# A change to a kernel

A Trainium2 kernel in Tile. Each change is traced through the code before it is run; then its result is given, and at the end why.

## The inputs

From the reference program:

~~~python
D_MODEL = 1024
BATCH = 1
SEQ = 512
DEPTH = 2
CTX_LEN = 256
GRID_W = 64
EPS = 1e-6
N_MOD = 9
D_FF = 2816
FNET_GROUPS = 4
FNET_GROUP_DIM = 128
FNET_DIM = FNET_GROUPS * FNET_GROUP_DIM
NA_HEADS = 8
NA_HEAD_DIM = 64
NA_DIM = NA_HEADS * NA_HEAD_DIM
NA_KH = 8
NA_KW = 16
AB_IN_DIM = FNET_DIM + 3 * NA_DIM
AB_OUT_DIM = FNET_DIM + NA_DIM
MLA_HEADS = 8
MLA_NOPE = 128
MLA_ROPE = 64
MLA_V = 128
MLA_Q_RANK = 384
MLA_KV_RANK = 128
MLA_IN_DIM = MLA_Q_RANK + MLA_KV_RANK + MLA_ROPE
ROPE_BASE = 10000.0
Q_BLOCK = 128
N_EVEN = (DEPTH + 1) // 2
N_ODD = DEPTH // 2
kernel_name = "hybrid_fnet_natten_mla_macaron_dit"
_drawn_inputs = setup_inputs
def setup_inputs(seed: int = 0) -> dict:
    key = jax.random.key(seed)
    ks = jax.random.split(key, 24)
    f32 = jnp.float32
    def nrm(k, shape, std):
        return jax.random.normal(k, shape, f32) * std
    return {
        "x": nrm(ks[0], (BATCH, SEQ, D_MODEL), 1.0),
        "c": nrm(ks[1], (BATCH, D_MODEL), 1.0),
        "ctx": nrm(ks[2], (BATCH, CTX_LEN, D_MODEL), 1.0),
        "c_ctx": nrm(ks[3], (D_MODEL,), 1.0),
        "ada_w": nrm(ks[4], (DEPTH, D_MODEL, N_MOD * D_MODEL), 0.5 * D_MODEL ** -0.5),
        "ada_b": nrm(ks[5], (DEPTH, N_MOD * D_MODEL), 0.02),
        "norm_g": 1.0 + nrm(ks[6], (DEPTH, 3, D_MODEL), 0.02),
        "ffn_w_gate": nrm(ks[7], (DEPTH, 2, D_MODEL, D_FF), D_MODEL ** -0.5),
        "ffn_w_up": nrm(ks[8], (DEPTH, 2, D_MODEL, D_FF), D_MODEL ** -0.5),
        "ffn_w_down": nrm(ks[9], (DEPTH, 2, D_FF, D_MODEL), D_FF ** -0.5),
        "ab_w_in": nrm(ks[10], (N_EVEN, D_MODEL, AB_IN_DIM), D_MODEL ** -0.5),
        "ab_rpb": nrm(ks[11], (N_EVEN, NA_HEADS, 2 * NA_KH - 1, 2 * NA_KW - 1), 0.1),
        "ab_w_out": nrm(ks[12], (N_EVEN, AB_OUT_DIM, D_MODEL), AB_OUT_DIM ** -0.5),
        "mla_w_in": nrm(ks[13], (N_ODD, D_MODEL, MLA_IN_DIM), D_MODEL ** -0.5),
        "mla_g_q": 1.0 + nrm(ks[14], (N_ODD, MLA_Q_RANK), 0.02),
        "mla_g_kv": 1.0 + nrm(ks[15], (N_ODD, MLA_KV_RANK), 0.02),
        "mla_w_uq": nrm(ks[16], (N_ODD, MLA_Q_RANK, MLA_HEADS * (MLA_NOPE + MLA_ROPE)), MLA_Q_RANK ** -0.5),
        "mla_w_uk": nrm(ks[17], (N_ODD, MLA_KV_RANK, MLA_HEADS * MLA_NOPE), MLA_KV_RANK ** -0.5),
        "mla_w_uv": nrm(ks[18], (N_ODD, MLA_KV_RANK, MLA_HEADS * MLA_V), MLA_KV_RANK ** -0.5),
        "mla_w_o": nrm(ks[19], (N_ODD, MLA_HEADS * MLA_V, D_MODEL), (MLA_HEADS * MLA_V) ** -0.5),
        "final_g": 1.0 + nrm(ks[20], (D_MODEL,), 0.02),
    }
def setup_inputs(seed=0):
    import zlib
    import numpy as np
    out = dict(_drawn_inputs(seed))
    spreads = {}
    factors = {'ctx': 2.76,
     'norm_g': 8.0,
     'ab_rpb': 8.0,
     'mla_g_q': 8.0,
     'mla_g_kv': 8.0,
     'final_g': 2.956}
    for name, (base, spread) in spreads.items():
        noise = np.random.default_rng([zlib.crc32(name.encode()), seed]).standard_normal(out[name].shape)
        drawn = base * np.exp(spread * noise) if base else spread * noise
        out[name] = __import__('jax').numpy.asarray(drawn.astype(out[name].dtype))
    for name, factor in factors.items():
        out[name] = (out[name] * factor).astype(out[name].dtype)
    return out
~~~

## The kernel

This version passes the check below. Parts that the changes do not touch are left out, as marked.

~~~python
from contextlib import ExitStack, contextmanager
import numpy as np
import concourse.bass as bass
import concourse.tile as tile
from concourse import mybir
from concourse.masks import make_identity
F32 = mybir.dt.float32
F32R = mybir.dt.float32r
AF = mybir.ActivationFunctionType
ALU = mybir.AluOpType
AX = mybir.AxisListType
P = 128
D = 1024
KD = D // P
SEQ = 512
CTX = 256
T = SEQ + CTX
FF = 2816
NF = FF // P
EPS = 1e-6
NEG = -1e30
LAT = (0, SEQ, 0)
CTXG = (SEQ, CTX, 1)
BOTH = (LAT, CTXG)
HALVES = ((0, 256, 0), (256, 256, 0))
NH = 260
NC = 130
def _program(tc, A, stages=None):
    nc = tc.nc
    es = ExitStack()
    PS = bass.MemoryType.PSUM
    def pool(name, bufs, stack=es, **kw):
        return stack.enter_context(tc.tile_pool(name=name, bufs=bufs, **kw))
    const = pool("const", 1)
    w32p = pool("w32p", 6)
    wp = pool("wp", 8)
# ... lines 37 to 40 left out
    def psum_scope(**tags):
        with ExitStack() as st:
            old = dict(psum)
            for tag, bufs in tags.items():
                psum[tag] = pool("ps_" + tag, bufs, st, space=PS)
            yield
            psum.clear()
            psum.update(old)
    def bgt():
        return psum["bg"].tile([P, 1024], F32, name="bg")
    def smt(tag="sm"):
        return psum[tag].tile([P, 512], F32, name=tag)
    ident = const.tile([P, P], F32, name="ident")
    make_identity(nc, ident)
    ones = const.tile([P, P], F32, name="ones")
    nc.vector.memset(ones, 1.0)
    eps = const.tile([P, 1], F32, name="eps")
    nc.vector.memset(eps, EPS)
    def cload(name, shape):
        t = const.tile(shape, F32, name="c_" + name)
        nc.scalar.dma_start(t, A[name])
        return t
# ... lines 63 to 68 left out
    sc = const.tile([P, KD, 2], F32, name="sc")
    nc.scalar.activation(sc, cond, AF.Silu)
    def make_sel(p):
        sel = p.tile([P, KD, 4, 32], F32R, name="sel")
        nc.vector.memset(sel.bitcast(F32), 0.0)
        for q in range(4):
            nc.scalar.copy(sel[:, :, q, 0:2], sc)
            nc.vector.tensor_tensor(sel[:, :, q, 2:4], sc, sel[:, :, q, 0:2].bitcast(F32), op=ALU.subtract)
        return sel
    onesel = const.tile([P, 2, 4, 32], F32R, name="onesel")
# ... lines 79 to 82 left out
    for k in range(KD):
        xk.append(const.tile([P, T], F32, name=f"x{k}"))
    def xload(k, g):
        sl = slice(g[0], g[0] + g[1])
        nc.sync.dma_start(xk[k][:, sl], A["xT"][k][:, sl])
    mod = [[const.tile([P, KD, 2], F32, name=f"mod{l}_{m}") for m in range(9)] for l in range(2)]
    amul = [[const.tile([P, KD, 2], F32, name=f"am{l}_{j}") for j in range(3)] for l in range(2)]
    def split(hi, lo, src, eng=None):
        nc.scalar.copy(hi, src)
        (eng or nc.vector).tensor_tensor(lo, src, hi.bitcast(F32), op=ALU.subtract)
    def wsplit(src, cols=512):
        hi = wp.tile([P, 512], F32R, name="whi")
        lo = wp.tile([P, 512], F32R, name="wlo")
        split(hi[:, :cols], lo[:, :cols], src)
        return hi, lo
    def wraw(src, ring=None):
        w = (ring or w32p).tile([P, 512], F32, name="w32")
        w = w[:, :src.shape[-1]]
        nc.sync.dma_start(w, src)
        return w
    def wload(src, ring=None):
        cols = src.shape[-1]
        out = []
        for c in range(0, cols, 512):
            n = min(512, cols - c)
            out.append(wsplit(wraw(src[:, c:c + n], ring), n))
        return out
    def wcols(w, c0, n=P):
        t, o = divmod(c0, 512)
        return [z[:, o:o + n] for z in w[t]]
    def mod_done(l, m):
        j, kind = divmod(m, 3)
        if kind == 1:
            nc.vector.scalar_tensor_tensor(amul[l][j], mod[l][m], 1.0, ng[:, 3 * l + j],
                                           op0=ALU.add, op1=ALU.mult)
        if kind == 2 and j != 1:
            nc.vector.tensor_scalar(mod[l][m], mod[l][m], 0.5, None, op0=ALU.mult)
    def mod_spread(l, m, ps, ncol, tpool, half=None):
        cols = 1024 if half is None else 512
        k0 = 4 * (half or 0)
        ks = slice(k0, k0 + cols // P)
        t = tpool.tile([P, cols], F32, name="gt", bufs=1)
# ... lines 125 to 135 left out
    def gemv_first(sel, tpool, ring):
        for m in (1, 0):
            ps = bgt()
            for k in range(KD):
                w = wload(A["ada_w"][0, k * P:(k + 1) * P, m * D:(m + 1) * D], ring=ring)
                xload(k, LAT if m == 1 else CTXG)
                st_ = sel[:, k].rearrange("p a b -> p (a b)")
                for half in range(2):
                    c = slice(half * 512, (half + 1) * 512)
                    nc.tensor.matmul(ps[:, c], st_, w[half][0], start=(k == 0), stop=False)
                    nc.tensor.matmul(ps[:, c], st_, w[half][1], start=False, stop=(k == KD - 1))
            mod_spread(0, m, ps, 4, tpool)
    def graw(src, p):
        w = p.tile([P, 512], F32, name="gw", bufs=2)
        nc.sync.dma_start(w, src)
        return w
    def gemv(l, m, acc_pool):
        for half in range(2):
            cols = slice(m * D + half * 512, m * D + (half + 1) * 512)
            acc = [acc_pool.tile([P, 512], F32, name=f"gacc{v}", bufs=1) for v in range(2)]
            for k in range(KD):
                w = graw(A["ada_w"][l, k * P:(k + 1) * P, cols], acc_pool)
                for v in range(2):
                    if k == 0:
                        nc.vector.tensor_scalar(acc[v], w, sc[:, k, v:v + 1], None, op0=ALU.mult)
                    else:
                        nc.vector.scalar_tensor_tensor(acc[v], w, sc[:, k, v:v + 1], acc[v],
                                                       op0=ALU.mult, op1=ALU.add)
                if k < KD - 1:
                    yield
            ps = smt("nr")
            for v in range(2):
                hi, lo = wsplit(acc[v])
                st_ = onesel[:, v].rearrange("p a b -> p (a b)")
                nc.tensor.matmul(ps, st_, hi, start=(v == 0), stop=False)
                nc.tensor.matmul(ps, st_, lo, start=False, stop=(v == 1))
            mod_spread(l, m, ps, 2, acc_pool, half)
            yield
    def gemv_pe(l, m, acc_pool, sel):
        for half in range(2):
            cols = slice(m * D + half * 512, m * D + (half + 1) * 512)
            ps = smt("nr")
            for k in range(KD):
                hi, lo = wsplit(graw(A["ada_w"][l, k * P:(k + 1) * P, cols], acc_pool))
                st_ = sel[:, k].rearrange("p a b -> p (a b)")
                nc.tensor.matmul(ps, st_, hi, start=(k == 0), stop=False)
                nc.tensor.matmul(ps, st_, lo, start=False, stop=(k == KD - 1))
                if k < KD - 1:
                    yield
            mod_spread(l, m, ps, 4, acc_pool, half)
            yield
    def rms_rows(srcs, n, dim, np_, adder=None, tag="sm"):
        adder = adder or nc.vector
        acc = np_.tile([P, 512], F32, name="acc", bufs=2)
        for i, s in enumerate(srcs):
            if i == 0:
                nc.scalar.activation(acc[:, :n], s, AF.Square)
            else:
                sq = np_.tile([P, 512], F32, name="sq", bufs=2)
# ... lines 195 to 200 left out
        st = tiny.tile([P, 12], F32, name="st")
# ... lines 202 to 209 left out
        dg = np_.tile([P, 512], F32, name="dg", bufs=1)
# ... lines 211 to 215 left out
    def norm(l, j, groups, hh, hl, np_):
        a = amul[l][j]
        sh = mod[l][3 * j]
        def one(t0, n, v, tag):
            with tc.high_priority(offset=400):
                pb = rms_rows([xk[k][:, t0:t0 + n] for k in range(KD)], n, D, np_, nc.gpsimd, tag)
            for k in range(KD):
                s = slice(t0, t0 + n)
                tmp = np_.tile([P, 512], F32, name="tmp", bufs=2)
                nc.vector.scalar_tensor_tensor(tmp[:, :n], xk[k][:, s], a[:, k, v:v + 1], pb[:, :n],
                                               op0=ALU.mult, op1=ALU.mult)
                hi, lo = hx(hh, k, t0, n), hx(hl, k, t0, n)
                nc.scalar.activation(hi, tmp[:, :n], AF.Identity, bias=sh[:, k, v:v + 1])
                nc.vector.scalar_tensor_tensor(lo, tmp[:, :n], sh[:, k, v:v + 1], hi.bitcast(F32),
                                               op0=ALU.add, op1=ALU.subtract)
        for i, (t0, n, v) in enumerate(groups):
            one(t0, n, v, "sm" if i else "nr")
    def mm3(out, whi, wlo, xhi, xlo, first=True, last=True, more=False):
        nc.tensor.matmul(out, whi, xhi, start=first, stop=False, skip_group_check=more)
        nc.tensor.matmul(out, whi, xlo, start=False, stop=False, skip_group_check=more)
        nc.tensor.matmul(out, wlo, xhi, start=False, stop=last, skip_group_check=more)
    def proj(outs, wts, hh, hl, groups, group_major=False):
        both = list(zip(outs, wts))
        if group_major:
            order = [(k, groups[0], b) for k in range(KD) for b in both]
            order += [(k, g, b) for g in groups[1:] for b in both for k in range(KD)]
        else:
            order = [(k, g, b) for k in range(KD) for g in groups for b in both]
        for k, (t0, n, v), (ps, w) in order:
            mm3(ps[:, t0:t0 + n], *wcols(w, k * P), hx(hh, k, t0, n), hx(hl, k, t0, n),
                k == 0, k == KD - 1)
    def down(acts, wts, gate, groups, ds=range(KD)):
        na = len(acts)
        for d in ds:
            pd = [smt() for _ in groups]
            for p, (t0, n, v) in zip(pd, groups):
                s = slice(t0, t0 + n)
                for i in range(na):
                    mm3(p[:, :n], *wcols(wts[i], d * P), acts[i][0][:, s], acts[i][1][:, s],
                        i == 0, i == na - 1)
                nc.vector.scalar_tensor_tensor(xk[d][:, s], p[:, :n], gate[:, d, v:v + 1], xk[d][:, s],
                                               op0=ALU.mult, op1=ALU.add)
    def hpool(stack):
        hp = [pool(f"hp{g}", 1, stack) for g in range(2)]
        out = []
        for z in "hl":
            out.append([[hp[g].tile([P, n], F32R, name=f"h{z}{g}{k}") for k in range(KD)]
                        for g, n in enumerate((SEQ, CTX))])
        return out
    def hx(h, k, t0, n):
        return h[0][k][:, t0:t0 + n] if t0 < SEQ else h[1][k][:, t0 - SEQ:t0 - SEQ + n]
    def wnorm(l, j, groups, nh, hp, cp, np_):
        a = amul[l][j]
        sh = mod[l][3 * j]
        B = {nm: ([hp.tile([P, nh], F32R, name=f"{nm}h{k}") for k in range(4)], [None] * 4)
             for nm in ("B11", "B21", "B22", "T1", "T2", "T3", "T4")}
        raw = {}
        def stage(name, k, kk, c0, c1, t0, v, pb, o=0):
            if (name, k) not in raw:
                raw[name, k] = (cp.tile([P, nh], F32, name="c") if name == "B21" else
                                hp.tile([P, nh], F32, name=f"r{name}{k}"))
            dst = raw[name, k][:, o:o + c1 - c0]
            nc.vector.scalar_tensor_tensor(dst, xk[kk][:, c0:c1], a[:, kk, v:v + 1], pb[:, c0 - t0:c1 - t0],
                                           op0=ALU.mult, op1=ALU.mult)
            nc.scalar.activation(dst, dst, AF.Identity, bias=sh[:, kk, v:v + 1])
        def block(name, k, src, home=None):
            tag = f"r{home}{k}" if home else f"{name}l{k}"
            B[name][1][k] = hp.tile([P, nh], F32R, name=f"{name}l{k}", tag=tag)
            split(B[name][0][k], B[name][1][k], raw[src, k])
        def sub(eng, k, dst, x, y):
            eng.tensor_tensor(raw[dst, k], raw[x, k], raw[y, k], op=ALU.subtract)
        def rms(t0, n, v, tag):
            with tc.high_priority(offset=400):
                return rms_rows([xk[k][:, t0:t0 + n] for k in range(KD)], n, D, np_, nc.gpsimd, tag)
        (t0, n, v), (t1, n1, v1) = groups
        pb = rms(t0, n, v, "nr")
        for h, nm in enumerate(("B11", "B21")):
            for k in range(4):
                stage(nm, k, 4 * h + k, 0, nh, 0, v, pb)
                block(nm, k, nm)
        if n > nh:
            for h, nm in enumerate(("B12", "B22")):
                for k in range(4):
                    stage(nm, k, 4 * h + k, nh, n, 0, v, pb)
        pb = rms(t1, n1, v1, "sm")
        for k in range(4):
            stage("B12", k, k, t1, t1 + n1, t1, v1, pb, t1 - nh)
            stage("B22", k, 4 + k, t1, t1 + n1, t1, v1, pb, t1 - nh)
            block("B22", k, "B22")
            sub(nc.vector, k, "B11", "B12", "B11")
            sub(nc.gpsimd, k, "B12", "B22", "B12")
            sub(nc.vector, k, "B22", "B22", "B11")
            block("T1", k, "B11")
        for k in range(4):
            sub(nc.gpsimd, k, "B21", "B21", "B22")
        for k in range(4):
            block("T2", k, "B22", "B11")
        for k in range(4):
            block("T3", k, "B12", "B22")
        for k in range(4):
            block("T4", k, "B21", "B12")
        return B
    def ffn(l, s, groups, parts, mods=(), first=False):
        n_all = sum(g[1] for g in groups)
        nh = n_all // 2
        np2 = NF // 2
        wi = 2 * l + s
        gate = mod[l][6 * s + 2]
        halves = (slice(0, nh), slice(nh, 2 * nh))
        with ExitStack() as st:
            if first:
                with ExitStack() as s0:
                    gemv_first(make_sel(pool("selp", 1, s0)), pool("g0", 1, s0), pool("ring", 14, s0))
            ap = pool("ap", 4, st, side="right")
            hp = pool("hp", 1, st)
            sp = pool("sp", 2, st)
            cp = pool("cp", 8, st)
            with ExitStack() as s0:
                B = wnorm(l, 2 * s, parts, nh, hp, cp, pool("np", 1, s0, side="right"))
            gs = ExitStack()
            if first:
                sel = make_sel(pool("selp", 1, gs, side="right"))
            gp = [pool("gp", 1, gs, side="right")]
            acts = {}
            def steps():
                if first:
                    yield from gemv_pe(l, 2, gp[0], sel)
                    gs.close()
                    gp[0] = pool("gp", 1, gs, side="right")
                for (l_, m_) in mods:
                    yield from gemv(l_, m_, gp[0])
            pump = steps()
            total = 2 * KD * (len(mods) + first)
            rate = total / (14.0 * (np2 - 2))
            done = [0.0]
            live = []
            def tick(n=1.0):
                if not live:
                    return
                done[0] += n * rate
                while done[0] >= 1:
                    next(pump, None)
                    done[0] -= 1
            class Mat:
                def __init__(self, kind, j, mate=None):
                    self.kind, self.j, self.mate = kind, j, mate
                    a11, a12 = self.load(0)
                    self.src = {1: a11, 2: a12, 3: a12, 6: a11}
                    self.xy = bgt()
                    self.X, self.Y = self.xy[:, 0:nh], self.xy[:, 512:512 + nh]
                    self.c, self.val, self.did = {}, {}, set()
                def load(self, i):
                    src = A["ffn_gu"][wi, self.kind, 2 * self.j + i]
                    return [wraw(src[:, t * 512:(t + 1) * 512]) for t in range(2)]
                def sums(self):
                    a21, a22 = self.load(1)
                    s1 = sp.tile([P, 512], F32, name="s")
                    nc.gpsimd.tensor_tensor(s1, a21, a22, op=ALU.add)
                    nc.gpsimd.tensor_tensor(a21, self.src[1], a21, op=ALU.subtract)
                    self.src.update({4: a22, 5: s1, 7: a21})
                def ctile(self):
                    return cp.tile([P, nh], F32, name="c")
                def product(self, p):
                    if p == 5:
                        self.sums()
                    w = [wsplit(self.src[p])]
                    if p == 5:
                        nc.gpsimd.tensor_tensor(self.src[6], self.src[5], self.src[6], op=ALU.subtract)
                    if {2, 5} <= self.did | {p} and p in (2, 5):
                        nc.gpsimd.tensor_tensor(self.src[3], self.src[3], self.src[6], op=ALU.subtract)
                    if p == 2:
                        self.Z = smt()[:, 0:nh]
                    out = {1: self.X, 5: self.Y, 2: self.Z if p == 2 else None, 6: self.X, 3: self.Y,
                           7: self.X, 4: self.X}[p]
                    hh, hl = B[{1: "B11", 2: "B21", 3: "B22", 4: "T4", 5: "T1", 6: "T2", 7: "T3"}[p]]
                    for k in range(4):
                        mm3(out, *wcols(w, k * P), hh[k], hl[k], k == 0 and p in (1, 2, 5), k == 3, p in (3, 4, 6, 7))
                    self.did.add(p)
                    if p in (1, 5, 6):
                        self.c[p] = self.ctile()
                        nc.scalar.copy(self.c[p], out)
                    if p == 2:
                        self.combine(0, 1, self.Z)
                    if p in (3, 6) and {3, 6} <= self.did:
                        self.combine(1, 6, self.Y)
                    if p == 7:
                        self.combine(3, 5, self.X)
                    if p == 4:
                        self.ready(2, self.X)
                    tick()
                def combine(self, q, p, ps):
                    nc.vector.tensor_tensor(self.c[p], ps, self.c[p], op=ALU.add)
                    self.ready(q, self.c[p])
                def ready(self, q, v):
                    if self.kind == 0:
                        g = v if q != 2 else self.ctile()
                        nc.scalar.activation(g, v, AF.Silu)
                        self.val[q] = g
                        return
                    i = 2 * self.j + q // 2
                    if i not in acts:
                        acts[i] = (ap.tile([P, T], F32R, name="ah"), ap.tile([P, T], F32R, name="al"))
                    ah, al = [t[:, halves[q % 2]] for t in acts[i]]
                    a32 = self.mate.val[q]
                    nc.vector.tensor_tensor(a32, a32, v, op=ALU.mult)
                    split(ah, al, a32)
            def dw(fs):
                out = [[] for _ in fs]
                for t in range(2):
                    for o, i in zip(out, fs):
                        o.append(wsplit(wraw(A["ffn_d"][wi, i][:, t * 512:(t + 1) * 512])))
                return out
            def D_(fs):
                down([acts[i] for i in fs], dw(fs), gate, groups)
                for i in fs:
                    del acts[i]
            g = Mat(0, 0)
            u = Mat(1, 0, g)
            for ps in ((1, 2), (5, 6, 3), (7,), (4,)):
                for m in (g, u):
                    for p in ps:
                        m.product(p)
            prev = None
            live.append(1)
            for j in range(1, np2):
                g = Mat(0, j)
                g.product(1)
                if prev:
                    prev.product(4)
                g.product(5)
                for p in (2, 6, 3, 7):
                    g.product(p)
                u = Mat(1, j, g)
                u.product(1)
                g.product(4)
                if j % 2 == 0 and j < np2 - 1:
                    D_(range(2 * j - 4, 2 * j))
                for p in (5, 2, 6, 3, 7):
                    u.product(p)
                prev = u
            for _ in pump:
                pass
            gs.close()
            fs = list(range(2 * (np2 - 3), NF))
            D_(fs[:2])
            u.product(4)
            ws = dw(fs[2:])
            for g_ in parts:
                down([acts[i] for i in fs[2:]], ws, gate, (g_,))
    def fnet():
        dq = [[dram.tile([P, T], F32, name=f"dq{c}_{i}") for i in range(2)] for c in range(4)]
        dk = [[dram.tile([P, T], F32, name=f"dk{c}_{i}") for i in range(2)] for c in range(4)]
        st = ExitStack()
        ap = pool("ap", 4, st, side="right")
        vst = ExitStack()
        a_acts = []
        with ExitStack() as s1:
            np_ = pool("np", 1, s1)
            hh, hl = hpool(s1)
            norm(0, 1, BOTH, hh, hl, np_)
            with ExitStack() as s2:
                tb = pool("tb", 1, s2)
                ft = pool("ft", 1, s2)
                qp = pool("qp", 1, s2)
                cdh = tb.tile([P, 256], F32R, name="cdh")
                cdl = tb.tile([P, 256], F32R, name="cdl")
                cnh = tb.tile([P, 4, 2, NH], F32R, name="cnh")
                cnl = tb.tile([P, 4, 2, NH], F32R, name="cnl")
                cch = tb.tile([P, 2, 2, NC], F32R, name="cch")
                ccl = tb.tile([P, 2, 2, NC], F32R, name="ccl")
                def tload(hi, lo, src):
                    cols = src.shape[-1]
                    for c in range(0, cols, 416):
                        z = slice(c, min(c + 416, cols))
                        split(hi[:, z], lo[:, z], wraw(src[:, z]), nc.gpsimd)
                def tables():
                    tload(cdh, cdl, A["t_cd"])
                    tload(cnh.rearrange("p t a b -> p (t a b)"), cnl.rearrange("p t a b -> p (t a b)"), A["t_cn"])
                    tload(cch.rearrange("p t a b -> p (t a b)"), ccl.rearrange("p t a b -> p (t a b)"), A["t_cc"])
                def project(cs, group_major=False):
                    w = [wload(A["ab_in"][c]) for c in cs]
                    p = [bgt() for _ in cs]
                    proj(p, w, hh, hl, BOTH, group_major)
                    return p
                def qk(c, which, pq=None):
                    if pq is None:
                        pq, = project([4 + 4 * which + c])
                    qh = qp.tile([P, T], F32R, name="qh")
                    ql = qp.tile([P, T], F32R, name="ql")
                    if which == 0:
                        nc.scalar.activation(qh, pq[:, :T], AF.Copy, scale=0.125)
                        nc.vector.scalar_tensor_tensor(ql, pq[:, :T], 0.125, qh.bitcast(F32),
                                                       op0=ALU.mult, op1=ALU.subtract)
                        for i, t in enumerate((qh, ql)):
                            tb_ = t.bitcast(F32)
                            nc.gpsimd.dma_start(dq[c][i][:, 0:384], tb_[:, 64:448])
                            nc.gpsimd.dma_start(dq[c][i][:, 384:448], tb_[:, 0:64])
                            nc.gpsimd.dma_start(dq[c][i][:, 448:768], tb_[:, 448:768])
                    else:
                        split(qh, ql, pq[:, :T])
                        for i, t in enumerate((qh, ql)):
                            nc.gpsimd.dma_start(dk[c][i], t.bitcast(F32))
                def fourier(pu):
                    uh = ft.tile([P, T], F32R, name="uh")
                    ul = ft.tile([P, T], F32R, name="ul")
                    split(uh, ul, pu[:, :T])
                    ah = ap.tile([P, T], F32R, name="ah")
                    al = ap.tile([P, T], F32R, name="al")
                    for (base, nt, ch, cl, m, half) in ((0, 4, cnh, cnl, NH, 260), (SEQ, 2, cch, ccl, NC, 129)):
                        abh = ft.tile([P, 1024], F32R, name="abh")
                        abl = ft.tile([P, 1024], F32R, name="abl")
                        for t2 in range(nt // 2):
                            pab = smt()
                            for i in range(2):
                                tt = 2 * t2 + i
                                ts_ = slice(base + tt * P, base + (tt + 1) * P)
                                mm3(pab[:, i * 256:(i + 1) * 256], uh[:, ts_], ul[:, ts_], cdh, cdl)
                            o = slice(t2 * 512, (t2 + 1) * 512)
                            split(abh[:, o], abl[:, o], pab)
                        pq = [smt() for _ in range(2)]
                        for z in (1, 0):
                            for tt in range(nt):
                                cs = slice(tt * 256 + z * P, tt * 256 + (z + 1) * P)
                                mm3(pq[z][:, 0:m], abh[:, cs], abl[:, cs], ch[:, tt, z, :], cl[:, tt, z, :],
                                    tt == 0, tt == nt - 1)
                        qs = np_.tile([P, 512], F32, name="tmp", bufs=2)
                        nc.scalar.copy(qs[:, :m], pq[1][:, 0:m])
                        n = nt * P
                        a32 = np_.tile([P, 512], F32, name="sq", bufs=2)
                        nc.vector.tensor_tensor(a32[:, 0:half], pq[0][:, 0:half], qs[:, 0:half], op=ALU.subtract)
                        rv = slice(259, 7, -1) if base == 0 else slice(127, 0, -1)
                        nc.vector.tensor_tensor(a32[:, half:n], pq[0][:, rv], qs[:, rv], op=ALU.add)
                        split(ah[:, base:base + n], al[:, base:base + n], a32[:, :n])
                    a_acts.append((ah, al))
                for g in range(4):
                    pq = None
                    if g == 0:
                        pu, pq = project([0, 4], True)
                        tables()
                    else:
                        pu, = project([g])
                    fourier(pu)
                    qk(g, 0, pq)
                    qk(g, 1)
            vp = pool("vp", 1, vst, side="right")
            V = vp.tile([P, 6, 8, P], F32R, name="V")
            for half in range(2):
                wv = [wload(A["ab_v"][half, kk]) for kk in range(2)]
                for tp2 in range(3):
                    pv = smt()
                    for e in range(2):
                        tt = 2 * tp2 + e
                        for k in range(KD):
                            mm3(pv[:, e * 256:(e + 1) * 256], hx(hh, k, tt * P, P), hx(hl, k, tt * P, P),
                                *wcols(wv[k // 4], (k % 4) * 256, 256), k == 0, k == KD - 1)
                    for e in range(2):
                        tt = 2 * tp2 + e
                        src = pv[:, e * 256:(e + 1) * 256].rearrange("p (h d) -> p h d", d=64)
                        hs = slice(4 * half, 4 * half + 4)
                        split(V[:, tt, hs, 0:64], V[:, tt, hs, 64:128], src)
        return st, ap, a_acts, vst, V, dq, dk
    def na(state):
        st, ap, a_acts, vst, V, dq, dk = state
        gate = mod[0][5]
        with ExitStack() as s3:
            kp = pool("kp", 3, s3)
            np2 = pool("np2", 3, s3)
            pp = pool("pp", 2, s3)
            op = pool("op", 1, s3)
            lo_h, hi_h = slice(0, 64), slice(64, 128)
            def stacks(c, e):
                hs = slice(64 * e, 64 * e + 64)
                q = kp.tile([P, T], F32R, name="qs")
                qb = q.bitcast(F32)
                nc.sync.dma_start(qb[hs], dq[c][0][hs])
                nc.sync.dma_start(qb[hi_h if e == 0 else lo_h], dq[c][1][hs])
                kt = kp.tile([P, T], F32R, name="kd")
                kb = kt.bitcast(F32)
                nc.sync.dma_start(kb[lo_h], dk[c][0][hs])
                nc.sync.dma_start(kb[hi_h], dk[c][0][hs])
                return q, kt
            def head(h, qs, qr, kd, kl, dst, o32):
                bt = np2.tile([P, 2, 256], F32, name="bt", bufs=2)
                nc.sync.dma_start(bt, A["na_bias"][h])
                pTh = pp.tile([P, 4, 512], F32R, name="pTh")
                pTl = pp.tile([P, 4, 512], F32R, name="pTl")
                kdc = kd[:, 0:SEQ].rearrange("p (c b) -> p c b", b=P)
                klc = kl[:, 0:SEQ].rearrange("p (c b) -> p c b", b=P)
                for b in range(4):
                    cs = slice(b, b + 2) if b < 3 else slice(0, 4, 3)
                    bs = slice(b * P, (b + 1) * P)
                    ps = smt("ss")
# ... lines 608 to 611 left out
                    s = np2.tile([P, 256], F32, name="s")
                    bias = bt[:, 0 if b < 3 else 1, :]
                    if b == 1:
                        nc.vector.tensor_tensor(s.rearrange("p (a b) -> p a b", b=P)[:, ::-1, :],
                                                ps[:, 0:256].rearrange("p (a b) -> p a b", b=P),
                                                bias.rearrange("p (a b) -> p a b", b=P), op=ALU.add)
                    else:
                        nc.vector.tensor_tensor(s, ps[:, 0:256], bias, op=ALU.add)
                    t = tiny.tile([P, 8], F32, name="t8")
# ... lines 621 to 623 left out
                    p = np2.tile([P, 512], F32, name="p")
# ... lines 625 to 629 left out
                    dg = np2.tile([P, P], F32, name="dg")
# ... lines 631 to 642 left out
                t = tiny.tile([P, 8], F32, name="t8")
                nc.vector.tensor_reduce(t[:, 0:2], ps.rearrange("p (b k) -> p b k", b=2), op=ALU.max, axis=AX.X,
                                        negate=True)
                p = np2.tile([P, 512], F32, name="p")
# ... lines 647 to 652 left out
                for b in range(2):
                    dg = np2.tile([P, P], F32, name="dg")
# ... lines 655 to 658 left out
                ch = pp.tile([P, 512], F32R, name="ch", bufs=1)
                cl = pp.tile([P, 512], F32R, name="cl", bufs=1)
# ... lines 661 to 664 left out
                for pt_ in (pTh, pTl):
                    ptv = pt_.rearrange("p s (a b) -> p s a b", b=P)
                    seq.append((pov[:, 0:4:3, :], V[:, 0, h, :], ptv[:, 0, 0:4:3, :]))
                    seq.append((po[:, 0:256], V[:, 1, h, :], pt_[:, 1, 0:256]))
                    seq.append((po[:, 128:384], V[:, 2, h, :], pt_[:, 0, 128:384]))
                    seq.append((po[:, 256:512], V[:, 3, h, :], pt_[:, 1, 256:512]))
                for i, (o, lh, rh) in enumerate(seq):
                    nc.tensor.matmul(o, lh, rh, start=(i == 0), stop=(i == len(seq) - 1))
                ot = op.tile([P, 512], F32, name="ot")
                nc.scalar.copy(ot[dst], po[64:128, :])
# ... lines 675 to 677 left out
                for c in range(2):
                    for i, pt_ in enumerate((ch, cl)):
                        nc.tensor.matmul(po[:, 0:256], V[:, 4 + c, h, :], pt_[:, c * 256:(c + 1) * 256],
                                         start=(c == 0 and i == 0), stop=(c == 1 and i == 1))
                ot = op.tile([P, 512], F32, name="ot")
                nc.scalar.copy(ot[dst, 0:256], po[64:128, 0:256])
                nc.vector.tensor_tensor(o32[dst, SEQ:T], po[0:64, 0:256], ot[dst, 0:256], op=ALU.add)
            def na_pair(c):
                kl = kp.tile([P, T], F32R, name="kl", bufs=2)
                o32 = op.tile([P, T], F32, name="o32")
                for e in range(2):
                    q, kt = stacks(c, e)
                    if e == 0:
                        nc.sync.dma_start(kl.bitcast(F32), dk[c][1])
                    hs = slice(64 * e, 64 * e + 64)
                    head(2 * c + e, q, hs, kt, kl, hs, o32)
                return o32
            def oact(o32):
                ah = ap.tile([P, T], F32R, name="ah")
                al = ap.tile([P, T], F32R, name="al")
                split(ah, al, o32)
                return ah, al
            def dwt(f0):
                return [wload(A["ab_out"][f0 + i]) for i in range(2)]
            o = na_pair(0)
            down(a_acts[0:2], dwt(0), gate, BOTH)
            b0 = oact(o)
            o = na_pair(1)
            down(a_acts[2:4], dwt(2), gate, BOTH)
            b1 = oact(o)
            b2 = oact(na_pair(2))
            o = na_pair(3)
            w01 = dwt(4)
            down([b0, b1], w01, gate, (LAT,))
            b3 = oact(o)
            w23 = dwt(6)
            down([b2, b3], w23, gate, (LAT,))
            down([b0, b1], w01, gate, (CTXG,))
            down([b2, b3], w23, gate, (CTXG,))
        vst.close()
        st.close()
    def mla():
        gate = mod[1][5]
        scale = 192.0 ** -0.5
        lo_h, hi_h = slice(0, 64), slice(64, 128)
        with ExitStack() as st:
            ap = pool("ap", 3, st, side="right")
            cp = pool("cp", 1, st, side="right")
            kvh = cp.tile([P, T], F32R, name="kvh")
            kvl = cp.tile([P, T], F32R, name="kvl")
            krh = cp.tile([P, T], F32R, name="krh")
            krl = cp.tile([P, T], F32R, name="krl")
            cth = cp.tile([P, 6, P], F32R, name="cth")
            ctl = cp.tile([P, 6, P], F32R, name="ctl")
            sq_ = ExitStack()
            rp_ = pool("rcp", 1, sq_, side="right")
            cqh = [rp_.tile([P, SEQ], F32R, name=f"cqh{i}") for i in range(3)]
            cql = [rp_.tile([P, SEQ], F32R, name=f"cql{i}") for i in range(3)]
            cos = rp_.tile([P, SEQ], F32, name="cos")
            sin = rp_.tile([P, SEQ], F32, name="sin")
            nc.scalar.dma_start(cos, A["t_cos"])
            nc.scalar.dma_start(sin, A["t_sin"])
            def rope(dst, src, tp):
                shf = tp.tile([P, SEQ], F32, name="shf", bufs=1)
                nc.vector.stream_shuffle(shf, src, [*range(16, 32), *range(16)])
                nc.vector.tensor_tensor(shf, shf, sin, op=ALU.mult)
                nc.vector.tensor_tensor(dst, src, cos, op=ALU.mult)
                nc.vector.tensor_tensor(dst, dst, shf, op=ALU.add)
            with ExitStack() as s1:
# ... lines 747 to 750 left out
                def zproj(cs, grps):
                    w = [wload(A["mla_in"][c]) for c in cs]
                    p = [bgt() for _ in cs]
                    proj(p, w, hh, hl, grps)
                    return p
                p = zproj([0, 1], (LAT,))
                zq = [zp.tile([P, SEQ], F32, name=f"zq{i}") for i in range(3)]
# ... lines 758 to 761 left out
                for i in range(3):
                    tmp = np_.tile([P, 512], F32, name="tmp", bufs=2)
# ... lines 764 to 766 left out
                kv32 = zp.tile([P, T], F32, name="kv32")
                nc.scalar.copy(kv32, pkv[:, :T])
                pr, = zproj([4], BOTH)
                zr = zp.tile([P, T], F32, name="zr")
# ... lines 771 to 777 left out
                kr32 = zp.tile([P, SEQ], F32, name="kr32")
# ... lines 779 to 789 left out
            with ExitStack() as s2:
                qp = pool("qp", 1, s2)
                def queries(c):
# ... lines 793 to 800 left out
                    qnh = qp.tile([P, 1024], F32R, name="qnh")
                    qnl = qp.tile([P, 1024], F32R, name="qnl")
# ... lines 803 to 808 left out
                    zr_ = qp.tile([P, SEQ], F32, name="zr_")
                    nc.scalar.copy(zr_, pr_)
                    r32 = qp.tile([P, SEQ], F32, name="r32")
                    rope(r32, zr_, qp)
                    qre = qa.tile([P, SEQ], F32R, name=f"qre{c}")
                    qro = qa.tile([P, SEQ], F32R, name=f"qro{c}")
# ... lines 815 to 818 left out
                    qph = qa.tile([P, 1024], F32R, name=f"qph{c}")
                    qpl = qa.tile([P, 1024], F32R, name=f"qpl{c}")
                    for e in range(2):
# ... lines 822 to 824 left out
                        split(qph[:, es_], qpl[:, es_], pqp)
                    qall.append((qph, qpl, qre, qro))
                for c in range(4):
                    queries(c)
            sq_.close()
            pp = pool("pp", 2, st)
            def attend(c):
                w = wraw(A["mla_ukv"][c][:, 256:512])
                uvh = up.tile([P, 256], F32R, name="uvh")
                uvl = up.tile([P, 256], F32R, name="uvl")
# ... lines 835 to 837 left out
                for e in range(2):
                    qr = hi_h if e else lo_h
                    qs = qro if e else qre
                    ah = ap.tile([P, SEQ], F32R, name="ah")
                    al = ap.tile([P, SEQ], F32R, name="al")
                    for hb in range(2):
                        pTh = pp.tile([P, 6, 256], F32R, name="pTh")
                        pTl = pp.tile([P, 6, 256], F32R, name="pTl")
                        for b2 in range(2):
# ... lines 847 to 859 left out
                            t = tiny.tile([P, 8], F32, name="t8")
                            nc.vector.tensor_reduce(t[:, 0:1], ps[:, :T], op=ALU.max, axis=AX.X)
                            nc.vector.tensor_scalar(t[:, 1:2], t[:, 0:1], -scale, None, op0=ALU.mult)
                            p = bp.tile([P, T], F32, name="p")
# ... lines 864 to 866 left out
                            dg = bp.tile([P, P], F32, name="dg")
# ... lines 868 to 879 left out
                        oh = bp.tile([P, 256], F32R, name="oh")
                        ol = bp.tile([P, 256], F32R, name="ol")
# ... lines 882 to 886 left out
                        split(ah[:, hs], al[:, hs], pv[:, 0:256])
                    out.append((ah, al))
                return out
            for c in range(4):
                acts = attend(c)
                wts = [wload(A["mla_o"][2 * c + i]) for i in range(2)]
                if c < 3:
                    down(acts, wts, gate, (LAT,))
                else:
                    for hv in HALVES:
                        down(acts, wts, gate, (hv,))
    def final():
        with ExitStack() as st:
            np_ = pool("np", 1, st)
            fp = pool("fp", 4, st)
            for (t0, n, v) in HALVES:
                sl = slice(t0, t0 + n)
                pb = rms_rows([xk[k][:, sl] for k in range(KD)], n, D, np_, nc.gpsimd, "sm" if t0 else "nr")
                for k in range(KD):
                    o = fp.tile([P, 512], F32, name="o")
                    nc.vector.scalar_tensor_tensor(o[:, :n], xk[k][:, sl], fg[:, k:k + 1], pb[:, :n],
                                                   op0=ALU.mult, op1=ALU.mult)
                    nc.sync.dma_start(A["out"][k][:, sl], o[:, :n])
    if stages and stages[0] != "f0":
        for k in range(KD):
            xload(k, LAT)
# ... lines 913 to 922 left out
    with psum_scope(**main):
        if "f0" in todo:
            ffn(0, 0, BOTH, BOTH, [(0, m) for m in range(3, 9)], first=True)
        if "m0" in todo:
            state = fnet()
    if "m0" in todo:
        with psum_scope(sm=2, ss=3, tps=2, po=1):
# ... lines 930 to 941 left out
def _perm(a):
    return a.reshape(8, 64, -1).transpose(1, 0, 2).reshape(512, -1)
# ... lines 944 to 970 left out
def _na_bias(rpb):
# ... lines 972 to 974 left out
    for tb in range(2):
        if tb == 0:
            qc = 8 + i // 8
            kc = ki // 8
            start = qc - 8
        else:
            qc = np.where(i < 64, i // 8, 56 + (i - 64) // 8)
            kc = np.where(ki < 128, ki // 8, 48 + (ki - 128) // 8)
# ... lines 983 to 989 left out
def _colunits(w):
    r, c = w.shape
    return w.reshape(r // P, P, c // P, P).transpose(2, 1, 0, 3).reshape(c // P, P, r)
def _layout(i):
    A = {}
# ... lines 995 to 1006 left out
    A["ffn_gu"] = np.stack([np.stack([_colunits(f[n][l, s]) for n in ("ffn_w_gate", "ffn_w_up")])
                            for l in range(2) for s in range(2)])
    A["ffn_d"] = f["ffn_w_down"].reshape(4, NF, P, D)
    w = f["ab_w_in"][0]
    A["ab_in"] = _colunits(w[:, :1536])
# ... lines 1012 to 1027 left out
def kernel(**inputs):
    import concourse.bacc as bacc
    from concourse.bass_utils import run_bass_kernel_spmd
    arrays = _layout(inputs)
    nc = bacc.Bacc("TRN2", target_bir_lowering=False, num_devices=1)
    A = {n: nc.dram_tensor("in_" + n, a.shape, F32, kind="ExternalInput").ap() for n, a in arrays.items()}
    A["out"] = nc.dram_tensor("out", (KD, P, SEQ), F32, kind="ExternalOutput").ap()
    with tile.TileContext(nc) as tc:
        _program(tc, A)
    r = run_bass_kernel_spmd(nc, [{"in_" + n: a for n, a in arrays.items()}], core_ids=[0])
    o = r.results[0]["out"].reshape(D, SEQ).T.reshape(64, 8, D).transpose(1, 0, 2).reshape(1, SEQ, D)
    return np.ascontiguousarray(o)
~~~

## The check

Each version is built for the chip and then run in the instruction-level simulator with its race detector on. The run must end, and the outputs must be finite and agree with the reference within bounds. A version can fail by a data race, a semaphore race, a deadlock, NaN or inf, wrong values, a read of memory that it has not written, or a refusal by the build. The simulator fills memory that was never written with NaN and refuses most reads of bytes that still belong to an earlier tile. Tile gives a tile its slot at its first write; tiles of one tag take their slots in the order in which the code first writes them, while other ready work may be reordered; a deadlock over slots is found when the kernel is built. The race detector takes semaphore waits and drains, with what follows from them, as order. Queue order serves between TensorE's matmuls and transposes, except in the row-tile case below; on another engine it does not order a compute instruction's write after an earlier compute instruction's read, whatever the distance. It also counts as data races, when nothing orders them, two engines on one PSUM bank and 32-partition quadrant, reads included; two matmuls from different row tiles of one tiling mode into one bank and quadrant; and two Pool instructions in which different Q7 cores both read or both write the same 16 partitions, the cores being counted from each operand's start partition. A wait on an engine's compute instruction covers its earlier compute instructions. Most reads of SBUF or PSUM bytes last written under another tensor's name are refused, padding included.

## Change 1, to the kernel above

~~~diff
--- before.py
+++ after.py
@@ -403,6 +403,7 @@
                     if p == 4:
                         self.ready(2, self.X)
                     tick()
+                    dstep(2 if first and self.j == 2 else 1)
                 def combine(self, q, p, ps):
                     nc.vector.tensor_tensor(self.c[p], ps, self.c[p], op=ALU.add)
                     self.ready(q, self.c[p])
@@ -425,10 +426,21 @@
                     for o, i in zip(out, fs):
                         o.append(wsplit(wraw(A["ffn_d"][wi, i][:, t * 512:(t + 1) * 512])))
                 return out
-            def D_(fs):
-                down([acts[i] for i in fs], dw(fs), gate, groups)
+            def dsteps(fs):
+                ws = [[] for _ in fs]
+                for t in range(2):
+                    for w, i in zip(ws, fs):
+                        w.append(wsplit(wraw(A["ffn_d"][wi, i][:, t * 512:(t + 1) * 512])))
+                    for d in range(4 * t, 4 * t + 4):
+                        down([acts[i] for i in fs], ws, gate, groups, (d,))
+                        yield
                 for i in fs:
                     del acts[i]
+            queue = []
+            def dstep(n):
+                for _ in range(n):
+                    while queue and next(queue[0], 0) == 0:
+                        queue.pop(0)
             g = Mat(0, 0)
             u = Mat(1, 0, g)
             for ps in ((1, 2), (5, 6, 3), (7,), (4,)):
@@ -438,6 +450,9 @@
             prev = None
             live.append(1)
             for j in range(1, np2):
+                if j < np2 - 1 and not (first and j == 1):
+                    for i in ((0, 1) if first and j == 2 else (j - 1,)):
+                        queue.append(dsteps((2 * i, 2 * i + 1)))
                 g = Mat(0, j)
                 g.product(1)
                 if prev:
@@ -448,20 +463,19 @@
                 u = Mat(1, j, g)
                 u.product(1)
                 g.product(4)
-                if j % 2 == 0 and j < np2 - 1:
-                    D_(range(2 * j - 4, 2 * j))
                 for p in (5, 2, 6, 3, 7):
                     u.product(p)
                 prev = u
             for _ in pump:
                 pass
             gs.close()
-            fs = list(range(2 * (np2 - 3), NF))
-            D_(fs[:2])
+            fs = range(2 * (np2 - 2), NF)
+            ws = dw(fs)
+            down([acts[i] for i in fs[:2]], ws[:2], gate, parts[:1], range(0, 4))
             u.product(4)
-            ws = dw(fs[2:])
-            for g_ in parts:
-                down([acts[i] for i in fs[2:]], ws, gate, (g_,))
+            down([acts[i] for i in fs[:2]], ws[:2], gate, parts[:1], range(4, 8))
+            down([acts[i] for i in fs[2:]], ws[2:], gate, parts[:1])
+            down([acts[i] for i in fs], ws, gate, parts[1:])
     def fnet():
         dq = [[dram.tile([P, T], F32, name=f"dq{c}_{i}") for i in range(2)] for c in range(4)]
         dk = [[dram.tile([P, T], F32, name=f"dk{c}_{i}") for i in range(2)] for c in range(4)]
~~~

### Trace

1. The hunks in order.
 - `product` gains `dstep(2 if first and self.j == 2 else 1)` after `tick()`.
 - `D_` becomes the generator `dsteps`. Each t takes two `w32` tiles and two `whi`/`wlo` tiles, and each step runs `down` for one d (two `sm` tiles when groups is BOTH). `queue` and `dstep` are new.
 - The j loop appends generators for acts pair j-1. For `first`, pairs 0 and 1 go in at j=2.
 - The call `D_(range(2 * j - 4, 2 * j))` goes.
 - The tail loads `ws = dw(fs)` for four acts before `u.product(4)` and splits the downs over `parts[:1]` and `parts[1:]`.

2. Python mechanics of `dstep`. A plain yield gives None, and `None == 0` is False, so the while stops after one step. An exhausted generator gives 0, is popped, and the next one is advanced in the same call. `queue` and `dstep` are bound before `g = Mat(0, 0)`. During the j=0 products the queue is empty. This part closes.

3. Step counts. NF = 22 and np2 = 11. A j trip with `prev` has 14 products, and one generator has 8 steps.
 - With `first` at j=2, there are 7 g products and 6 u products at two steps each. `prev.product(4)` has self.j = 1 and gives one. That makes 27 calls against 16 steps, so the queue is empty at the end.
 - Every later j up to 9 gives 14 calls against 8 steps, again ending empty.
 - The last append is at j=9, for acts 16 and 17. The tail takes `range(18, 22)`. No acts index is dropped or doubled.

4. Who writes the acts before each step reads them? `ready(q)` uses `i = 2 * self.j + q // 2` and `halves[q % 2]`. For pair j:
 - acts[2j] gets both halves at p=2 and at p=3 or 6.
 - acts[2j+1] gets halves[1] at p=7 (q=3).
 - acts[2j+1] gets halves[0] only at p=4 (q=2).
 For j from 1 to 9, p=4 of u runs in the next trip as `prev.product(4)`, after `g.product(1)`.

5. Trace of f0 at j=3. The queue is empty and receives `dsteps((4, 5))`. `g.product(1)` ends with `dstep(1)`, which runs `down` for d=0 over BOTH. Its matmuls read `acts[i][0][:, s]` with s = 0:512 for acts[5]. Columns 0:384 of that tile are written only by `prev.product(4)`, the next statement. Could leftover steps of an older generator shield it? Step 3 shows none remain. At j=2 the shield does exist, since pair 0 takes the first eight steps and pair 0 was completed before the loop. From j=3 the read precedes its write in the code, so Tile can only order the later write behind the read. The slot last held an earlier act, so a simulator run would meet bytes of another tile.

6. Slots of `ap`, 4 for `ah` and 4 for `al`. In f0, acts 0..3 fill them. acts[4] is first written at u's p=2 of j=2. Pair 0's eight steps are issued by then: g1 gives 2, prev4 gives 1, g5 reaches 5, g2 7, g6 9. Pair 1 finishes in the same trip, before acts[6] at j=3. In the tail acts 18..21 are four. This closes.

7. `w32`, 6 slots. After g5, the tiles a11, a12, a21 and a22 may be live. `dsteps` adds two raws, each freed by its own split, so the peak is 6. After g1 the live ones are a11, a12 and prev's a22, plus two. Neither waits for a later statement of its own tag. This closes.

8. `whi`/`wlo` inside the loop, 8 slots each from `wp = pool("wp", 8)`. A generator holds at most 4, and a product's split holds one. Step 9 of f0 moves to pair 1 after pair 0's last uses, so the total stays under 8 apart from ordinary waits on work already issued.

9. `whi` in the tail. `dw(fs)` with fs = 18..21 makes 2 × 4 = 8 splits, which is every slot. Which of them can be freed before `u.product(4)`?
 - The first `down` uses `ws[:2]` for d 0..3 on `parts[:1]`.
 - The final `down([acts[i] for i in fs], ws, gate, parts[1:])` uses all eight, over all d.
 - `wnorm` unpacks two groups from `parts`, so `parts[1:]` is not empty.
 So all eight stay live until the last statement. `u.product(4)` then runs `w = [wsplit(self.src[p])]`, a ninth `whi` and a ninth `wlo`.

10. Can the last `down` be scheduled ahead to free one? Its columns, 512:768 for BOTH or 256:512 for HALVES, lie in halves[1], so its acts data do not need p=4. Its `sm` tiles, however, are first written after those of `down([acts[i] for i in fs[2:]], ws[2:], gate, parts[:1])`, eight tiles of the same tag. PSUM has 8 banks. `bg` takes at least two and `nr` at least one, so `sm` has at most 5 slots. The `psum_scope` numbers are left out, but this bound suffices. The sixth of those eight must wait until an earlier one is evacuated. Each evacuation needs its accumulation finished with acts[21] over `parts[:1]`, whose columns start at 0, in halves[0]. That half comes from `u.product(4)`.

11. The cycle: `u.product(4)` needs a `whi` slot. The slot needs the last `down`. That needs an `sm` slot, which needs the middle `down` completed, and that needs acts[21] halves[0] from `u.product(4)`. Same-tag first-write order forbids the ninth `whi` going before the eight. The replaced code loaded only two acts' weights before `u.product(4)` and the other four acts' weights after it, so it held no such set.

12. Remaining places. `Z` is read by `combine(0, 1, self.Z)` before the `dstep` of that product, so the new `sm` tiles do not split that use. The residual adds on `xk[d]` are all VectorE read-modify-writes that Tile tracks. The changed split of groups covers each (act, d, part) once. No operand changes engine or dtype.

13. Two faults stand. The unwritten half of acts[5] at j=3 would be met only by a simulator run. The tail cycle over `wp` holds under any reordering that keeps same-tag order, and is found while the kernel is built, so it comes first. The forecast is a deadlock at build, with the early read of acts[2j+1] as the second fault behind it.

Verdict before the run: it deadlocks (chance of passing: 2 in 100).

### Result

The version deadlocked.

~~~text
DeadlockException: Deadlock detected!
Tile whi_6208 (needed by I-6210, InstTensorCopy from kernel.py::91) is waiting for a slot of tag 'whi' (without tag= or offset=, a tile's tag is its name) of pool 'wp' (bufs=8); all of that tag's slots are held by whi_6130, whi_6136, whi_6142, whi_6148, whi_6154, whi_6160, whi_6166, whi_6172.
Tile w32_6786 (needed by I-6787, InstDMACopy from kernel.py::101) is waiting for a slot of tag 'w32' (without tag= or offset=, a tile's tag is its name) of pool 'w32p' (bufs=6); all of that tag's slots are held by w32_6019, w32_6660, w32_6666, w32_6672, w32_6678, w32_6782.
Tile sm_6283 (needed by I-6284, InstMatmult from kernel.py::234) is waiting for a slot of tag 'sm' (without tag= or offset=, a tile's tag is its name) of pool 'ps_sm' (bufs=3); all of that tag's slots are held by sm_6259, sm_6267, sm_6275.
If the tiles on a line above must be live at the same time, raise bufs= for their tag or give some of them another tag.
  line 1049, in kernel: with tile.TileContext(nc) as tc:
~~~

## Trying a fix

Steps 9 to 11 name the cycle: `ws = dw(fs)` holds all eight `whi` slots, whi_6130 to whi_6172; whi_6208 is the split of `u.product(4)`, and sm_6283 waits in the downs behind it. Step 5's early read needs a later append too.

~~~diff
--- before.py
+++ after.py
@@ -451,7 +451,4 @@
             live.append(1)
             for j in range(1, np2):
-                if j < np2 - 1 and not (first and j == 1):
-                    for i in ((0, 1) if first and j == 2 else (j - 1,)):
-                        queue.append(dsteps((2 * i, 2 * i + 1)))
                 g = Mat(0, j)
                 g.product(1)
@@ -459,5 +456,10 @@
                     prev.product(4)
                 g.product(5)
-                for p in (2, 6, 3, 7):
+                for p in (2, 6):
+                    g.product(p)
+                if j < np2 - 1 and not (first and j == 1):
+                    for i in ((0, 1) if first and j == 2 else (j - 1,)):
+                        queue.append(dsteps((2 * i, 2 * i + 1)))
+                for p in (3, 7):
                     g.product(p)
                 u = Mat(1, j, g)
@@ -471,8 +473,9 @@
             gs.close()
             fs = range(2 * (np2 - 2), NF)
-            ws = dw(fs)
+            ws = dw(fs[:2])
             down([acts[i] for i in fs[:2]], ws[:2], gate, parts[:1], range(0, 4))
             u.product(4)
             down([acts[i] for i in fs[:2]], ws[:2], gate, parts[:1], range(4, 8))
+            ws += dw(fs[2:])
             down([acts[i] for i in fs[2:]], ws[2:], gate, parts[:1])
             down([acts[i] for i in fs], ws, gate, parts[1:])
~~~

Four weight tiles precede `u.product(4)`, eight follow it. Appending before `g.product(3)` follows `prev.product(4)` and, in f0, the sixteenth pump step at rate 112/126, which finishes `gate`; the old place read it unfinished. Nine calls cover eight steps; f0 runs ten before u's p=2 reuses an act slot and eighteen for sixteen. `w32` peaks at six. Left-out mod schedules of other ffns are the main risk, since pair 0 starts at j=1. Chance of passing: 85 in 100.

The patched version passed the check.

The run confirms that the patched version builds and passes; it was not run on a chip. The patch cures the tail cycle. It gives up preloading the last two acts' weights and the first placements in each trip. No run tested the moved append alone. "eight follow it" should read: four more follow, making eight. That `gate` was read unfinished rests partly on left-out lines of `mod_spread`. The append does not itself follow the sixteenth pump step. The rate 112/126 is stored slightly below 8/9, so the 18 ticks before `g.product(3)` sum to just under 16 and give 15 steps. The sixteenth runs in the `tick()` of `g.product(3)`, still ahead of that product's `dstep`.

## Why change 1 failed

The rule comes from the stated slot order and the message: tiles of one tag take slots in code order, and a slot frees only after its tile's last use, which for these `whi` tiles is their last reader. Before the change, only two acts' weights, four `whi`, preceded `u.product(4)`.

Two faults lay behind the cycle. Both have one rule: a read placed in the code before the write that should feed it is ordered ahead of that write, so it finds the tile unfilled. The first is the read of acts[5] in step 5.

The second, which the trace does not name, is in f0. `gemv_pe(l, 2, ...)` fills `gate` over 16 pump steps, and its second `mod_spread` comes in the sixteenth. `g.product(1)` at j=2 is the 14th counted product, and 14 × 112/126 gives only 12 steps. The fifth `dstep` advance, in `g.product(5)`, already reads `gate` at d=4, after 14 steps; that half was likely unwritten. The replaced `D_` ran after `g.product(4)`, the 22nd.

On a chip. The build stops while the instructions are being ordered, so no program exists and nothing reaches a chip.

The trace in hindsight. Steps 9 to 11 decided it: eight held `whi`, the ninth in `u.product(4)`, and the link back through `sm`. Step 10's bound of at most 5 `sm` slots, formed without the left-out counts, holds; the message prints 3, so already the fourth tile waits.

Step 3 is wrong in "27 calls against 16 steps": j=2 has 7 + 1 + 6 = 14 `dstep` calls, offering 27 advances. The queue still empties.

Step 13's "Two faults stand" misses the early read of `gate` in f0; the trace never set the pump's progress against the first `down`. Neither early read was run, since the build stopped first. The patched version places its append after `g.product(6)`, and the first `dstep` to use it comes after the `tick()` of `g.product(3)`, so both reads follow their writes in the code.

To carry over. When weight loads are moved ahead of a product that splits weights from the same pool, count the tiles of that tag held to their last reader, add the product's own, and check whether that last reader waits, through its data or another tag's slots, on the product. When work is moved earlier between generators, check every operand it reads, including one that another generator fills step by step.
